# A change to a kernel

A Trainium2 kernel in Tile. Each change is traced through the code before it is run; then its result is given, and at the end why.

## The inputs

From the reference program:

~~~python
D_MODEL = 2048
BATCH = 1
SEQ = 256
DEPTH = 2
CHUNK = 64
Q_BLOCK = 128
D_MIX = D_MODEL
D_ATT = D_MIX // 2
D_SSM = D_MIX - D_ATT
N_HEADS = 8
HEAD_DV = D_ATT // N_HEADS
HEAD_DK = HEAD_DV // 2
SSM_GROUP = 16
N_GROUPS = D_SSM // SSM_GROUP
STATE = 64
N_BUCKETS = 32
MAX_DISTANCE = 128
EPS = 1e-6
NEG_INF = -1e30
D_IN = 4 * D_ATT + 2 * D_SSM
kernel_name = "hybrid_diffattn_s5_parallel_heads"
_drawn_inputs = setup_inputs
def setup_inputs(seed: int = 0) -> dict:
    key = jax.random.key(seed)
    ks = jax.random.split(key, 20)
    f32 = jnp.float32
    nrm = lambda k, shape, s: jax.random.normal(k, shape, f32) * s
    x = jax.random.normal(ks[0], (BATCH, SEQ, D_MODEL), f32)
    rel_bias = nrm(ks[1], (N_BUCKETS, N_HEADS), 0.1)
    pre_norm_g = 1.0 + nrm(ks[2], (DEPTH, D_MODEL), 0.02)
    post_norm_g = 1.0 + nrm(ks[3], (DEPTH, D_MODEL), 0.02)
    w_in = nrm(ks[4], (DEPTH, D_MODEL, D_IN), D_MODEL ** -0.5)
    lambda_q1 = nrm(ks[5], (DEPTH, HEAD_DK), 0.1)
    lambda_k1 = nrm(ks[6], (DEPTH, HEAD_DK), 0.1)
    lambda_q2 = nrm(ks[7], (DEPTH, HEAD_DK), 0.1)
    lambda_k2 = nrm(ks[8], (DEPTH, HEAD_DK), 0.1)
    subln_g = 1.0 + nrm(ks[9], (DEPTH, HEAD_DV), 0.02)
    ssm_a_re = -0.5 + nrm(ks[10], (DEPTH, N_GROUPS, STATE), 0.01)
    ssm_a_im = (math.pi * jnp.arange(STATE, dtype=f32))[None, None, :] + nrm(ks[11], (DEPTH, N_GROUPS, STATE), 0.01)
    ssm_log_dt = jax.random.uniform(ks[12], (DEPTH, N_GROUPS), f32, math.log(1e-3), math.log(1e-1))
    ssm_b_re = nrm(ks[13], (DEPTH, N_GROUPS, STATE, SSM_GROUP), (2 * SSM_GROUP) ** -0.5)
    ssm_b_im = nrm(ks[14], (DEPTH, N_GROUPS, STATE, SSM_GROUP), (2 * SSM_GROUP) ** -0.5)
    ssm_c_re = nrm(ks[15], (DEPTH, N_GROUPS, SSM_GROUP, STATE), (2 * STATE) ** -0.5)
    ssm_c_im = nrm(ks[16], (DEPTH, N_GROUPS, SSM_GROUP, STATE), (2 * STATE) ** -0.5)
    ssm_d = nrm(ks[17], (DEPTH, D_SSM), 1.0)
    w_glu = nrm(ks[18], (DEPTH, D_SSM, 2 * D_SSM), D_SSM ** -0.5)
    w_out = nrm(ks[19], (DEPTH, D_MIX, D_MODEL), D_MIX ** -0.5)
    return {"x": x, "rel_bias": rel_bias, "pre_norm_g": pre_norm_g, "post_norm_g": post_norm_g,
            "w_in": w_in, "lambda_q1": lambda_q1, "lambda_k1": lambda_k1,
            "lambda_q2": lambda_q2, "lambda_k2": lambda_k2, "subln_g": subln_g,
            "ssm_a_re": ssm_a_re, "ssm_a_im": ssm_a_im, "ssm_log_dt": ssm_log_dt,
            "ssm_b_re": ssm_b_re, "ssm_b_im": ssm_b_im, "ssm_c_re": ssm_c_re,
            "ssm_c_im": ssm_c_im, "ssm_d": ssm_d, "w_glu": w_glu, "w_out": w_out}
def setup_inputs(seed=0):
    import zlib
    import numpy as np
    out = dict(_drawn_inputs(seed))
    spreads = {}
    factors = {'subln_g': 2.802,
     'ssm_a_re': 8.0,
     'ssm_b_re': 3.039,
     'ssm_b_im': 3.097,
     'ssm_c_re': 3.063,
     'ssm_c_im': 3.01}
    for name, (base, spread) in spreads.items():
        noise = np.random.default_rng([zlib.crc32(name.encode()), seed]).standard_normal(out[name].shape)
        drawn = base * np.exp(spread * noise) if base else spread * noise
        out[name] = __import__('jax').numpy.asarray(drawn.astype(out[name].dtype))
    for name, factor in factors.items():
        out[name] = (out[name] * factor).astype(out[name].dtype)
    return out
~~~

## The kernel

This version passes the check below. Parts that the changes do not touch are left out, as marked.

~~~python
import math
from collections import deque
from contextlib import ExitStack
import concourse.bass as bass
import concourse.tile as tile
from concourse import mybir
from concourse._compat import with_exitstack
from concourse.masks import make_identity
F32 = mybir.dt.float32
F32R = mybir.dt.float32r
I32 = mybir.dt.int32
AF = mybir.ActivationFunctionType
ALU = mybir.AluOpType
AX = mybir.AxisListType
DEPTH = 2
D = 2048
HEADS = 8
NPAIR = 32
EPS = 1e-6
NK = 3.0 / 16.0
DK = math.sqrt(D)
NEG = -1e30
MAGIC = 12582912.0
SC = 70
# ... lines 25 to 27 left out
TB = 38
PG = 1
CAP = 1500.0
RES = 0.0
SA = 51
SD = 2
SB = (75, 65)
SE = (2, 2)
PB = (80, 79)
PD = (1, 1)
F0 = 7
EB = 400
W3 = 4
WB = 1
LT = 6
LB = 2
SX = 144
NA = 2
TPS = ([(0, 1024), (1024, 1024)], [(0, 512), (512, 768), (1280, 768)])
WY = 2
UB = 1500
YS = (3, 3)
GELU_C = math.sqrt(2.0 / math.pi)
BUCKET_STARTS = [0, 1, 2, 3, 4, 5, 6, 7, 8, 12, 16, 23, 32, 46, 64, 91]
COL = {"q": 0, "k": 1024, "v": 2048, "za": 3072, "u": 4096, "zs": 5120}
@with_exitstack
def hybrid_trunk(ctx: ExitStack, tc, x, rel_bias, pre_norm_g, post_norm_g, w_in, lambda_q1, lambda_k1,
# ... lines 55 to 57 left out
    V, A, P, G, SY = nc.vector, nc.scalar, nc.tensor, nc.gpsimd, nc.sync
    cp = ctx.enter_context(tc.tile_pool(name="cp", bufs=1))
    rp = ctx.enter_context(tc.tile_pool(name="rp", bufs=1))
    wp = ctx.enter_context(tc.tile_pool(name="wp", bufs=5))
    sp = ctx.enter_context(tc.tile_pool(name="sp", bufs=3))
    tp = ctx.enter_context(tc.tile_pool(name="tp", bufs=3))
    t5 = ctx.enter_context(tc.tile_pool(name="t5", bufs=2))
    ty = ctx.enter_context(tc.tile_pool(name="ty", bufs=1))
    scp = ctx.enter_context(tc.tile_pool(name="sc", bufs=1))
    st = ctx.enter_context(tc.tile_pool(name="st", bufs=2))
    pa = ctx.enter_context(tc.tile_pool(name="pa", bufs=4, space=bass.MemoryType.PSUM))
    pb = ctx.enter_context(tc.tile_pool(name="pb", bufs=4, space=bass.MemoryType.PSUM))
    dp = ctx.enter_context(tc.tile_pool(name="dp", bufs=1, space=bass.MemoryType.DRAM))
    def R(i, name, dt=F32):
        return rp.tile([128, 2048], dt, tag=f"r{i}", name=name)
    def side(name):
        return pb.tile([128, 512], F32, tag="side", name=name)
    def acc(name):
        return pa.tile([128, 512], F32, tag="acc", name=name)
    def tmp(name):
        return tp.tile([128, 256], F32, tag="tmp", name=name)
    def tmp5(name):
        return t5.tile([128, 512], F32, tag="tmp5", name=name)
    load = [0.0]
    pload = [0.0]
    def tpose(o, i, idn):
        P.transpose(o, i, idn)
        pload[0] += 0.85 * i.shape[0]
    def cost(o):
        n = 1
        for d in o.shape[1:]:
            n *= d
        load[0] += 68 + n / 0.96
        return 68 + n / 0.96
    def mm4(o, l, r, start, stop):
        n, m = r.shape[-1], l.shape[-1]
        pload[0] += max(4 * n, 512) / 2.4 / (128 // max(m, 32)) * (1.0 if m > 64 else 1.7)
        mm(o, l, r, start, stop)
    def mm(o, l, r, start, stop):
        P.matmul(o, lhsT=l, rhs=r, start=start, stop=stop, skip_group_check=True)
    def tt(o, a, b, op):
        V.tensor_tensor(o, a, b, op=op)
        return cost(o)
    def mul(o, a, b):
        return tt(o, a, b, ALU.mult)
    def stt(o, a, s, b, op0, op1):
        V.scalar_tensor_tensor(out=o, in0=a, scalar=s, in1=b, op0=op0, op1=op1)
        return cost(o)
    def ts(o, a, s1, s2, op0, op1=None):
        if op1 is None:
            V.tensor_scalar(o, a, s1, None, op0=op0)
        else:
            V.tensor_scalar(o, a, s1, s2, op0=op0, op1=op1)
        return cost(o)
    def act(o, i, f, **kw):
        A.activation(out=o, in_=i, func=f, **kw)
    ident = cp.tile([128, 128], F32, name="ident")
    ones = cp.tile([128, 128], F32, name="ones")
    eye16 = cp.tile([128, 16], F32, name="eye16")
    bias = cp.tile([128, HEADS, 256], F32, name="bias")
    prm = cp.tile([128, 50], F32, name="prm")
    apow = cp.tile([128, 2, 64, 4], F32, name="apow")
    a4s = cp.tile([128, 2, 64], F32, name="a4s")
    cf = cp.tile([128, 2, 64], F32, name="cf")
    nlam = cp.tile([128, 2], F32, name="nlam")
    rbc = cp.tile([128, 256], F32, name="rbc")
    rst = cp.tile([128, 2, 2], F32, name="rst")
    ssx = cp.tile([128, 2, 5], F32, name="ssx")
    sso = cp.tile([128, 2, 5], F32, name="sso")
    t0t = cp.tile([128, 8, 64], F32, name="t0t")
    kt = cp.tile([128, 4, 2, 64], F32, name="kt")
    tabs = dp.tile([128, 3072], F32, name="tabs")
    tab = dp.tile([8, 384], F32, name="tab")
    uds = dp.tile([128, 2048], F32, name="uds")
    xsave = dp.tile([256, D], F32, name="xsave")
# ... lines 133 to 139 left out
    for l in range(DEPTH):
        chunks += [(l, "U4", n) for n in range(4)] + [(l, "u", b) for b in range(4, 8)]
        for seg in ("q", "k"):
            chunks += [(l, seg, b) for b in range(8)]
        for n in range(2):
            for seg in ("v", "za"):
                chunks += [(l, seg, 4 * n + j) for j in range(4)]
        for seg, n in (("zs", 8), ("glu", 8), ("out", 16)):
            chunks += [(l, seg, b) for b in range(n)]
    NCH = len(chunks)
    LAYER = NCH // DEPTH
    raw = {}
    split = {}
    def emit_dma(hs):
        if hs >= 2 * NCH:
            return
        l, seg, b = chunks[hs // 2]
        h = hs % 2
        t = wp.tile([128, 1024], F32, tag="raw", name="raw")
        raw[hs] = t
        if seg in ("u", "q", "k"):
            c0 = COL[seg] + 128 * b
            src = w_in_v[l][:, 8 * h:8 * h + 8, c0:c0 + 128]
        elif seg == "glu":
            k0, c0 = 4 * (b % 2) + 2 * h, 1024 * (1 - b // 2 % 2) + 512 * (b // 4)
            src = w_glu_v[l][:, k0:k0 + 2, c0:c0 + 512]
        elif seg == "U4":
            src = w_in_v[l][:, 4 * b + 2 * h:4 * b + 2 * h + 2, COL["u"]:COL["u"] + 512]
        elif seg == "out":
            k0, c0 = 4 * (b % 4) + 2 * h, 512 * (b // 4)
            src = w_out_v[l][:, k0:k0 + 2, c0:c0 + 512]
        else:
            k0, c0 = 4 * (b % 4) + 2 * h, COL[seg] + 512 * (b // 4)
            src = w_in_v[l][:, k0:k0 + 2, c0:c0 + 512]
        tv = t.rearrange("p (k c) -> p k c", k=src.shape[1])
        if hs == 0:
            for kk in range(2):
                SY.dma_start(out=tv[:, kk], in_=src[:, kk])
        else:
            SY.dma_start(out=tv, in_=src)
    weave = deque()
    late = {}
    urgent = deque()
    def fill(budget, force=False):
        while (budget > 0 and weave) or (urgent and (force or budget > 0)):
            if urgent:
# ... lines 186 to 195 left out
    def emit_hi(hs, halves=False):
# ... lines 197 to 202 left out
        elif hs == 2 * LAYER - LB:
            hold = rp.tile([128, 2048], F32R, tag="U", name="hold")
            hi = hold[:, 0:1024]
            late[hs] = hold[:, 1024:2048]
        else:
            hi = sp.tile([128, 1024], F32R, tag="hi", name="hi")
        for p in range(1 + halves):
            c = slice(512 * p, 512 * p + 512) if halves else slice(0, 1024)
            act(hi[:, c], raw[hs][:, c], AF.Copy)
        split[hs] = (hi, None)
    def emit_lo(hs, budget, halves=False):
# ... lines 214 to 216 left out
        lo = late[hs] if hs in late else sp.tile([128, 1024], F32R, tag="lo", name="lo")
        hf = hi.bitcast(F32)
        if (weave and budget > 0) or urgent:
            budget = UB if urgent else budget
            fill(budget / 3)
            for p in range(2):
                c = slice(512 * p, 512 * p + 512)
                tt(lo[:, c], src[:, c], hf[:, c], ALU.subtract)
                fill(budget / 3)
        elif halves:
            for p in range(2):
                c = slice(512 * p, 512 * p + 512)
                tt(lo[:, c], src[:, c], hf[:, c], ALU.subtract)
        else:
            tt(lo, src, hf, ALU.subtract)
        split[hs] = (hi, lo)
    def newton_ops(o, v, n, i=0):
        y = st.tile([128, n], F32, tag=f"nwy{n}{i}", name="nwy")
        h = st.tile([128, n], F32, tag=f"nwh{n}{i}", name="nwh")
        yield ts(y.bitcast(I32), v.bitcast(I32), -0.5, float(0x5F380000), ALU.mult, ALU.add)
        yield mul(h, y, y)
        yield mul(h, h, v)
        yield stt(h, h, -10.0 / 3.0, h, ALU.add, ALU.mult)
        yield ts(v, v, 9.0 / 64.0, None, ALU.mult)
        yield stt(y, h, 5.0, y, ALU.add, ALU.mult)
        yield mul(h, y, y)
        yield mul(h, h, v)
        yield stt(o, h, -3.0, y, ALU.add, ALU.mult)
    def newton(o, v, n):
        for _ in newton_ops(o, v, n):
            pass
    S = {}
    gens = []
    starts = {}
    def at(hs, g):
        starts.setdefault(hs, []).append(g)
    waiting = {}
    def advance(g):
        waiting.pop(g, None)
        try:
            r = next(g)
            if r:
                waiting[g] = r
        except StopIteration:
            gens.remove(g)
    def run_first(hs):
        gens.extend(starts.pop(hs, []))
        for g in list(gens):
            if g not in waiting:
                advance(g)
    def run_second():
        room = 4
        again = True
        while again:
            again = False
            for g in list(gens):
                if waiting.get(g, 9) <= room:
                    room -= waiting[g]
                    advance(g)
                    again = True
    def until(key):
        while key not in S:
            yield
# ... lines 280 to 293 left out
    def params_gen():
# ... lines 295 to 309 left out
        def T(nm):
            names.setdefault(nm, len(names))
            return w[:, names[nm]]
        act(T("ar"), ps[:, 0:64], AF.Copy)
        act(T("ai"), ps[:, 64:128], AF.Copy)
        act(T("ld"), ps[:, 128:192], AF.Copy)
        act(bt[0:8, 1024:1344], ps[0:8, 192:512], AF.Copy)
        act(bt[0:8, 1344:1408], ps2[0:8, 0:64], AF.Copy)
        act(prm[:, 32:50], ps2[:, 64:82], AF.Copy)
        weave.append(params_ops(T, bt))
        SY.dma_start(out=tab, in_=bt[0:8, 1024:1408])
# ... lines 321 to 335 left out
    def both(*gs):
        gs = list(gs)
        while gs:
            for g in list(gs):
                try:
                    yield next(g)
                except StopIteration:
                    gs.remove(g)
    def params_ops(T, bt):
# ... lines 345 to 360 left out
        def trig_ops():
            t, n, r, x2, s, c = T("tt"), T("tn"), T("tr"), T("x2"), T("sn"), T("cs")
            yield ts(t, T("th"), 1.0 / (2 * math.pi), MAGIC, ALU.mult, ALU.add)
            yield ts(n, t, MAGIC, None, ALU.subtract)
# ... lines 365 to 389 left out
        def cf_ops():
            yield ts(T("nr"), pr[0], 1.0, None, ALU.subtract)
            yield mul(T("den"), T("ar"), T("ar"))
            yield mul(T("d2"), T("ai"), T("ai"))
            yield tt(T("den"), T("den"), T("d2"), ALU.add)
            V.reciprocal(out=T("den"), in_=T("den"))
            yield cost(T("den"))
            for o, p, q, op in ((0, T("nr"), pi[0], ALU.add), (1, pi[0], T("nr"), ALU.subtract)):
                yield mul(T("d2"), p, T("ar"))
                yield mul(T("d3"), q, T("ai"))
                yield tt(T("d2"), T("d2"), T("d3"), op)
                yield mul(cf[:, o], T("d2"), T("den"))
        def pow_ops():
            for e, s, o in ((1, 0, 0), (2, 1, 0), (3, 1, 1)):
                yield mul(T("p2"), pr[s], pr[o])
                yield mul(T("p3"), pi[s], pi[o])
                yield tt(pr[e], T("p2"), T("p3"), ALU.subtract)
                yield mul(T("p2"), pr[s], pi[o])
                yield mul(T("p3"), pi[s], pr[o])
                yield tt(pi[e], T("p2"), T("p3"), ALU.add)
        yield from both(cf_ops(), pow_ops())
        V.tensor_copy(a4s[:, 1], pi[3])
# ... lines 412 to 419 left out
        act(le, le, AF.Exp)
        yield tt(bt[0:2, 1794:1795], le[:, 1:2], le[:, 0:1], ALU.subtract)
        yield ts(bt[0:2, 1796:1798], ident[0:2, 0:2], bt[0:2, 1794:1795], None, ALU.mult)
        S["lam"] = True
    def prep_gen(l, slots):
        K = f"{l}"
# ... lines 426 to 442 left out
        for a in range(2):
            for hb in range(2):
# ... lines 445 to 450 left out
                for d in range(2):
                    rows = slice(64 * d, 64 * d + 64)
                    act(cmv[rows, 16 * hb:16 * hb + 16, a, 16 * d:16 * d + 16], psv[rows, :, d], AF.Copy,
                        scale=1.0 if a == 0 else -1.0)
                    act(ccv[rows, a, 16 * hb:16 * hb + 16], psv[rows, :, d], AF.Copy)
        yield from until("pw")
        while l and not S["zfree"]:
            yield
        if l == 0:
            zb = rp.tile([128, 4096], F32, tag="big", name="zb")
# ... lines 461 to 477 left out
        yield
        act(t0t, ps.rearrange("p (b q) -> p b q", b=8), AF.Copy)
        yield
        dd = tcn[:, 896:1024].rearrange("p (b c) -> p b c", b=8)
        mul(dd, eye16.unsqueeze(1).to_broadcast([128, 8, 16]), dsk[l].unsqueeze(2).to_broadcast([128, 8, 16]))
        tt(t0t[:, :, 48:64], t0t[:, :, 48:64], dd, ALU.add)
        S["cmfree" + K] = True
        if l:
# ... lines 486 to 492 left out
        for b0 in range(0, 8, nb):
# ... lines 494 to 504 left out
            for b, ps in zip(range(b0, b0 + nb), pss):
                psv = ps.rearrange("p (h a g q) -> p h a g q", h=2, a=2, g=2)
                wv = wi[b // 4].rearrange("p (b h r a q) -> p b h r a q", b=4, h=2, r=2, a=2)[:, b % 4]
                for r in range(2):
                    for g in range(2):
                        act(wv[64 * g:64 * g + 64, :, r], psv[64 * r:64 * r + 64, :, :, g], AF.Copy)
            if l and b0 == WB - 1:
                for _ in range(WY):
# ... lines 513 to 515 left out
    def z_ops(l, bv, zt, tcn):
        cfl = [cf[:, a, 32 * l:32 * l + 32] for a in range(2)]
        apl = [apow[:, a, 32 * l:32 * l + 32, :] for a in range(2)]
        for hf in range(2):
# ... lines 520 to 527 left out
            yield mul(t, bi, ci)
            yield tt(zl[:, 0], zl[:, 0], t, ALU.subtract)
            yield mul(zl[:, 1], bi, cr)
            yield mul(t, br, ci)
            yield tt(zl[:, 1], zl[:, 1], t, ALU.add)
            z0 = [zl[:, a].unsqueeze(2).to_broadcast([128, 16, 3, 16]) for a in range(2)]
            ap = [apl[a][:, ms, 0:3][:, :, ::-1].unsqueeze(3).to_broadcast([128, 16, 3, 16]) for a in range(2)]
            t = tcn[:, 0:768].rearrange("p (m e c) -> p m e c", e=3, c=16)
            yield mul(zv[:, 0, :, 0:3], z0[0], ap[0])
            yield mul(t, z0[1], ap[1])
            yield tt(zv[:, 0, :, 0:3], zv[:, 0, :, 0:3], t, ALU.subtract)
            yield mul(zv[:, 1, :, 0:3], z0[1], ap[0])
            yield mul(t, z0[0], ap[1])
            yield tt(zv[:, 1, :, 0:3], zv[:, 1, :, 0:3], t, ALU.add)
        S[f"z{l}"] = True
    def g_ops(l, ccv, tcn, gslots):
# ... lines 544 to 547 left out
        for hf in range(2):
# ... lines 549 to 555 left out
            yield mul(tg, cc[1], ap[1])
            yield tt(gv[:, :, 0], gv[:, :, 0], tg, ALU.subtract)
            yield mul(gv[:, :, 1], cc[0], ap[1])
            yield mul(tg, cc[1], ap[0])
# ... lines 560 to 563 left out
    def build(l, m):
# ... lines 565 to 571 left out
        for i in range(2):
            k = 2 * m + i
            act(S["hthi"][:, k], pss[i][:, 256 * i:256 * i + 256], AF.Copy, scale=pre_g[l][:, k:k + 1])
        for i in range(2):
            k = 2 * m + i
            stt(S["htlo"][:, k], pss[i][:, 256 * i:256 * i + 256], pre_g[l][:, k:k + 1],
                S["hthi"].bitcast(F32)[:, k], ALU.mult, ALU.subtract)
    def rstd_gen(l):
        xt = S["xt"]
        for n in range(4):
# ... lines 582 to 584 left out
            yield
        dg = tmp("dg")
        def ops():
            v = st.tile([128, 2], F32, tag="nv", name="nv")
            V.tensor_reduce(out=v, in_=ssx, axis=AX.X, op=ALU.add)
            yield 70
            yield from newton_ops(rst[:, 0], v, 2)
            yield ts(rst[:, 1], rst[:, 0], -0.5 * NK * DK, None, ALU.mult)
            yield ts(rst[:, 0], rst[:, 0], -NK * DK, None, ALU.mult)
            for t in range(2):
                yield ts(dg[:, 128 * t:128 * t + 128], ident, rst[:, 0, t:t + 1], None, ALU.mult)
            S[f"rst{l}"] = True
# ... lines 597 to 600 left out
        mm4(ps[:, 0:256], ones, dg, True, True)
        act(rbc, ps[:, 0:256], AF.Copy)
        S[f"rbc{l}"] = True
        yield
    def u_store(b0):
        cut = lambda t: t.rearrange("p (m b c) -> p m (b c)", m=4, b=8)[:, :, 64 * b0:64 * b0 + 256]
        SY.dma_start(out=cut(uds), in_=cut(S["u"]))
    def u_load(b0):
        src = uds.rearrange("(q g n) (m r) -> g m n q r", q=4, g=2, m=4)
        dst = S["U"].rearrange("p (q b) c -> p q (b c)", q=4)
        c = slice(64 * b0, 64 * b0 + 256)
        for g in range(2):
            for m in range(4):
                r = 64 * g + 16 * m
                SY.dma_start(out=dst[r:r + 16, :, c], in_=src[g, m, :, :, c])
    def toep_gen(l):
        S["t0"] = R(0, "t0").rearrange("p (j k i q c) -> p j k i q c", j=4, k=2, i=4, q=4)
        G.memset(S["t0"], 0.0)
        yield from until(f"cmfree{l}")
        yield 1
        ps = side("psu")
        for j in range(4):
            tpose(ps[:, 128 * j:128 * j + 128], t0t[:, 2 * j:2 * j + 2].rearrange("p k c -> p (k c)"), ident)
        yield
        for g in range(2):
            act(kt[:, :, g].rearrange("p j (q c) -> p j q c", q=4),
                ps.rearrange("p (j q g c) -> p j q g c", j=4, q=4, g=2)[:, :, :, g], AF.Copy)
        tv = S["t0"].rearrange("p j k i q c -> p j k i (q c)")
        yield
        for i in range(4):
            yield
            for g in range(2):
                for k in range(2):
                    SY.dma_start(out=tv[64 * g:64 * g + 16 * i + 16, :, k, i], in_=kt[64 * k + 48 - 16 * i:64 * k + 64, :, g])
        yield
    def s_gen(l):
        yield from until(f"wi{l}")
        H = rp.tile([128, 2, NPAIR, 64], F32, tag="big", name="H")
        S["H"] = H
        G.memset(H[:, :, :, 0:1], 0.0)
        U = S["U"]
        for b0 in range(0, 8, 2):
            while b0 >= 4 and not S["u2"]:
                yield
            yield 2
            pss = [side("pss") for _ in range(2)]
            for b, ps in zip((b0, b0 + 1), pss):
                wi = S[f"wi{l}"][b // 4]
                for q in range(4):
                    for a in range(2):
                        for g in range(2):
                            rows = slice(64 * g, 64 * g + 64)
                            c = 256 * a + 64 * q
                            mm4(ps[rows, c:c + 64], wi[rows, b % 4, 2 * q + a], U[rows, 8 * q + b], True, True)
            yield
            for b, ps in zip((b0, b0 + 1), pss):
                psv = ps.rearrange("p (a q c) -> p a q c", a=2, q=4)
                act(H[:, :, 4 * b:4 * b + 4, 1:64], psv[:, :, :, 0:63], AF.Copy)
        yield
        weave.append(scan_ops(l))
    def scan_ops(l):
        H = S["H"]
        ar = apow[:, 0, 32 * l:32 * l + 32, 3].unsqueeze(1).to_broadcast([128, 2, 32])
        ai = a4s[:, :, 32 * l:32 * l + 32]
        for s in range(2, 64):
            t1 = scp.tile([128, 2, 32], F32, tag="sc1", name="sc1")
            t2 = scp.tile([128, 2, 32], F32, tag="sc2", name="sc2")
            yield mul(t1, H[:, :, :, s - 1], ar) + SC
            yield mul(t2, H[:, ::-1, :, s - 1], ai)
            yield tt(t1, t1, H[:, :, :, s], ALU.add) + SC
            yield tt(H[:, :, :, s], t1, t2, ALU.add) + SC
        S[f"h{l}"] = True
    def y_gen(l, j):
        H, U = S["H"], S["U"]
# ... lines 675 to 679 left out
        py = [side("psy"), side("psz")]
        for q in range(4):
            for a in range(3):
                for k in range(2):
                    b = 2 * j + k
                    for g in range(2):
                        rows = slice(64 * g, 64 * g + 64)
                        po = py[g][64 * k:64 * k + 64, 64 * q:64 * q + 64]
                        if a < 2:
                            mm(po, H[rows, a, 4 * b + q], gc[rows, k, q, a], a == 0, False)
                        else:
                            mm(po, U[rows, 8 * q + b], S["t0"][rows, j, k, :, q], False, True)
                        pload[0] += 45
        S[f"ym{l}{j}"] = True
        yield
        yt = ty.tile([128, 1024], F32, tag="y", name="y")
        y, sq = yt[:, 0:512], yt[:, 512:1024]
        for g in range(2):
            pv = py[g][:, 0:256].rearrange("p (q i c) -> p i q c", q=4, i=4)
            cut = lambda t: t.rearrange("p (i q g c) -> p i q g c", q=4, i=4, g=2)[:, :, :, g]
            act(cut(y), pv, AF.Copy)
            act(cut(sq), pv, AF.Square, scale=math.sqrt(0.044715))
        stt(sq, sq, 1.0, y, ALU.add, ALU.mult)
# ... lines 703 to 714 left out
        yield
        hv = S["ghi"].rearrange("p (b c i) -> p i b c", b=8, i=4)[:, :, 2 * j:2 * j + 2]
        lv = S["glo"].rearrange("p (b c i) -> p i b c", b=8, i=4)[:, :, 2 * j:2 * j + 2]
        yv = pg.rearrange("p (i b c) -> p i b c", i=4, b=2)
        act(hv, yv, AF.Copy)
        tt(lv, yv, hv.bitcast(F32), ALU.subtract)
        S[f"y{l}{j}"] = True
    BLK = (slice(256, 384), slice(0, 256))
    def soft_gen(l, h):
        q, k = S["q"], S["k"]
        if h == 0:
            S["att"] = R(2, "att")
            S["as"] = st.tile([128, 3, 16], F32, tag="as", name="as")
# ... lines 728 to 734 left out
            for m in range(2):
                rows = slice(64 * m, 64 * m + 64)
                mm4(lg[m][:, o:o + n], q[rows, 256 * h + 128 * t:256 * h + 128 * t + 128], k[rows, 256 * h:256 * h + n], True, True)
        yield
        mx = st.tile([128, 4], F32, tag="mx", name="mx")
        sm = st.tile([128, 4], F32, tag="sm", name="sm")
        for m, p in enumerate((w_, e_)):
            for b, bb in enumerate((slice(128, 256), slice(0, 256))):
                V.tensor_tensor_reduce(out=p[:, BLK[b]], in0=lg[m][:, BLK[b]], in1=bias[:, h, bb], op0=ALU.add,
                                       op1=ALU.min, scale=-1.0, scalar=3e38, accum_out=mx[:, 2 * m + b:2 * m + b + 1])
                cost(p[:, BLK[b]])
        for m, p in enumerate((w_, e_)):
            for b in range(2):
                j = 2 * m + b
                act(p[:, BLK[b]], p[:, BLK[b]], AF.Exp, scale=-1.0, bias=mx[:, j:j + 1], accum_out=sm[:, j:j + 1])
        yield
        rc = s1[:, 0:2, 2 * h:2 * h + 2]
        V.reciprocal(out=rc, in_=sm.rearrange("p (m b) -> p m b", m=2))
        load[0] += 72
        cc = st.tile([128, 2], F32, tag="cc", name="cc")
        stt(cc, sm[:, 0:2], nlam[:, l:l + 1], rc[:, 1], ALU.mult, ALU.mult)
        for b in range(2):
            stt(w_[:, BLK[b]], e_[:, BLK[b]], cc[:, b:b + 1], w_[:, BLK[b]], ALU.mult, ALU.add)
        S[f"w{l}{h}"] = True
    def pv_gen(l, h):
        yield from until(f"w{l}{h}")
        v, za, s1 = S["v"], S["za"], S["as"]
        w_ = S["att"][:, 384 * (h % 4):384 * (h % 4) + 384]
        yield 1
        ps = side("pwt")
        for j in range(3):
            tpose(ps[:, 128 * j:128 * j + 128], w_[:, 128 * j:128 * j + 128], ident)
        yield
        wt = scp.tile([128, 384], F32, tag="wt", name="wt")
        act(wt, ps[:, 0:384], AF.Copy)
        yield 1
        po = side("po")
        vv = v.rearrange("p (t c) -> p t c", t=2)[:, :, 128 * h:128 * h + 128]
        mm4(po[:, 0:128], wt[:, 256:384], vv[:, 0], True, True)
        mm4(po[:, 128:256], wt[:, 0:128], vv[:, 0], True, False)
        mm4(po[:, 128:256], wt[:, 128:256], vv[:, 1], False, True)
        yield
        for b in range(2):
            j = tmp("junk")
            act(j[:, 0:128], po[:, 128 * b:128 * b + 128], AF.Square, accum_out=s1[:, 2, 2 * h + b:2 * h + b + 1])
        zv = za.rearrange("p (t c) -> p t c", t=2)[:, :, 128 * h:128 * h + 128]
        mul(zv, zv, po[:, 0:256].rearrange("p (t c) -> p t c", t=2))
        S[f"att{l}{h}"] = True
        if h % 4 == 3:
            w = slice(2 * (h - 3), 2 * (h - 3) + 8)
            sc = st.tile([128, 8], F32, tag=f"scal{h // 4}", name="scal")
            lam_init = 0.8 - 0.6 * math.exp(-0.3 * l)
            def ops():
                a = st.tile([128, 8], F32, tag="a8", name="a8")
                yield mul(a, s1[:, 2, w], s1[:, 0, w])
                yield stt(a, a, 1.0 / 128, s1[:, 0, w], ALU.mult, ALU.mult)
                yield ts(a, a, EPS, None, ALU.add)
                yield from newton_ops(sc, a, 8)
                yield stt(sc, sc, -NK * (1.0 - lam_init), s1[:, 0, w], ALU.mult, ALU.mult)
                yield mul(sc.rearrange("p (h t) -> p h t", t=2), sc.rearrange("p (h t) -> p h t", t=2),
                          rst[:, 1].unsqueeze(1).to_broadcast([128, 4, 2]))
                S[f"scal{l}{h // 4}"] = sc
            yield
            urgent.append(ops())
    def attfin_gen(l, h):
        yield from until(f"scal{l}{h // 4}")
        sc = S[f"scal{l}{h // 4}"]
        za = S["za"]
        for t in range(2):
            c = slice(1024 * t + 128 * h, 1024 * t + 128 * h + 128)
            act(za[:, c], za[:, c], AF.Copy, scale=sc[:, 2 * (h % 4) + t:2 * (h % 4) + t + 1])
        yield
        yield 1
        ps = side("psf")
        for t in range(2):
            tpose(ps[:, 128 * t:128 * t + 128], za[:, 1024 * t + 128 * h:1024 * t + 128 * h + 128], ident)
        yield
        act(S["mxhi"][:, h], ps[:, 0:256], AF.Copy, scale=subg[l])
        stt(S["mxlo"][:, h], ps[:, 0:256], subg[l], S["mxhi"].bitcast(F32)[:, h], ALU.mult, ALU.subtract)
        yield
    def evac(l, seg, b, ac):
        if seg in ("U4", "u"):
            yield from until(f"rbc{l}")
            for j, a in enumerate(ac):
                bb = j if seg == "U4" else b
                o = S["u"].rearrange("p (m b c) -> p b c m", m=4, b=8)[:, bb]
                mul(o, a[:, 0:256].rearrange("p (c m) -> p c m", m=4),
                    rbc.rearrange("p (c m) -> p c m", m=4))
        elif seg in ("q", "k"):
            stt(S[seg][:, 256 * b:256 * b + 256], ac[0][:, 0:256], 0.125 if seg == "q" else 1.0, rbc, ALU.mult, ALU.mult)
        elif seg == "v":
            for t in range(2):
                c0 = 1024 * t + 512 * (b // 4)
                act(S["v"][:, c0:c0 + 512], ac[t], AF.Copy, scale=rst[:, 0, t:t + 1])
        elif seg in ("za", "zs"):
            th = []
            for t in range(2):
                th.append(tmp5("th"))
                act(th[t], ac[t], AF.Tanh, scale=rst[:, 1, t:t + 1])
            yield
            for t in range(2):
                c0 = 1024 * t + 512 * (b // 4)
                stt(S[seg][:, c0:c0 + 512], th[t], 1.0, ac[t], ALU.add, ALU.mult)
        elif seg == "glu":
            n = b // 4
            if b % 4 == 1:
                S["th"] = [tmp5("thg") for _ in range(2)]
                for t in range(2):
                    act(S["th"][t], ac[t], AF.Tanh, scale=0.25)
                yield
                for t in range(2):
                    c0 = 1024 * t + 512 * n
                    stt(S["th"][t], S["th"][t], 1.0, S["zs"][:, c0:c0 + 512], ALU.add, ALU.mult)
            else:
                g = S["th"]
                for t in range(2):
                    stt(g[t], ac[t], rst[:, 1, t:t + 1], g[t], ALU.mult, ALU.mult)
                yield
                for p in range(2):
                    yield 1
                    ps = side("psm")
                    for i in range(2):
                        for t in range(2):
                            c = 128 * (2 * p + i)
                            tpose(ps[:, 256 * i + 128 * t:256 * i + 128 * t + 128], g[t][:, c:c + 128], ident)
                    k = 8 + 4 * n + 2 * p
                    psv = ps.rearrange("p (i c) -> p i c", i=2)
                    act(S["mxhi"][:, k:k + 2], psv, AF.Copy, scale=0.25)
                    stt(S["mxlo"][:, k:k + 2], psv, 0.25, S["mxhi"].bitcast(F32)[:, k:k + 2], ALU.mult, ALU.subtract)
        elif seg == "out":
            n = b // 4
            for t in range(2):
                j = tmp5("junk")
                act(j, ac[t], AF.Square, accum_out=sso[:, t, n:n + 1])
            if n == 3:
                for t in range(2):
                    act(S["mg"][:, t, 1536:2048], ac[t], AF.Copy, scale=-NK * DK)
                return
            for t in range(2):
                stt(S["mg"][:, t, 512 * n:512 * n + 512], ac[t], -NK * DK, S["pg"][:, 512 * n:512 * n + 512], ALU.mult, ALU.mult)
        yield
    def main(hs, only=None):
        i, h = divmod(hs, 2)
        l, seg, b = chunks[i]
        hi, lo = split[hs]
        if seg == "U4":
            if i % LAYER == 0 and h == 0:
                S["acc"] = [acc(f"ac{j}") for j in range(4)]
            hv = hi.rearrange("p (k c) -> p k c", k=2)
            lv = lo.rearrange("p (k c) -> p k c", k=2)
            def one(kk, j):
                k = 4 * b + 2 * h + kk
                o = S["acc"][j][:, 0:256]
                c = slice(128 * j, 128 * j + 128)
                mm(o, hv[:, kk, c], S["hthi"][:, k], k == 0, False)
                mm(o, hv[:, kk, c], S["htlo"][:, k], False, False)
                mm(o, lv[:, kk, c], S["hthi"][:, k], False, k == 15)
            if b == 3 and h == 1:
                for j in range(4):
                    for kk in range(2):
                        one(kk, j)
            else:
                for kk in range(2):
                    for j in range(4):
                        one(kk, j)
            done = b == 3 and h == 1
        elif seg in ("u", "q", "k"):
            if h == 0:
                S["acc"] = [side("acu") if i % LAYER == 4 else acc("ac")]
            o = S["acc"][0][:, 0:256]
            hv = hi.rearrange("p (k c) -> p k c", k=8)
            lv = lo.rearrange("p (k c) -> p k c", k=8)
            for kk in range(8):
                k = 8 * h + kk
                mm(o, hv[:, kk], S["hthi"][:, k], k == 0, False)
                mm(o, hv[:, kk], S["htlo"][:, k], False, False)
                mm(o, lv[:, kk], S["hthi"][:, k], False, k == 15)
            done = h == 1
        else:
            nb = 2 if seg == "glu" else 4
            if b % nb == 0 and h == 0:
                S["acc"] = [acc("ac0"), acc("ac1")]
            hv = hi.rearrange("p (k c) -> p k c", k=2)
            lv = lo.rearrange("p (k c) -> p k c", k=2)
            if seg == "glu":
                assert f"y{l}{(2 * b + h) % 4}" in S
                ah, al = (S[n].rearrange("p (k c) -> p k c", k=8) for n in ("ghi", "glo"))
            else:
                ah, al = (S["mxhi"], S["mxlo"]) if seg == "out" else (S["hthi"], S["htlo"])
            done = b % nb == nb - 1 and h == 1
            kl = 4 * nb - 1
            if only is not None:
                done = False
                order = ((0, only), (1, only))
            else:
                order = ((0, 0), (1, 0), (0, 1), (1, 1)) if done else ((0, 0), (0, 1), (1, 0), (1, 1))
            for kk, t in order:
                k = 4 * (b % nb) + 2 * h + kk
                o = S["acc"][t]
                c = slice(128 * t, 128 * t + 128)
                mm(o, ah[:, k, c], hv[:, kk], k == 0, False)
                mm(o, ah[:, k, c], lv[:, kk], False, False)
                mm(o, al[:, k, c], hv[:, kk], False, k == kl)
        if done:
            S["done"] = evac(l, seg, b, S["acc"])
    def norm_ops(t):
        v = st.tile([128, 1], F32, tag=f"nv{t}", name="nv")
        V.tensor_reduce(out=v, in_=sso[:, t], axis=AX.X, op=ALU.add)
        yield
        yield from newton_ops(S["rs2"][:, t:t + 1], v, 1, t)
    def rowend(t):
        j = tmp5("junk")
        act(j, S["acc"][t], AF.Square, accum_out=sso[:, t, 3:4])
        act(S["mg"][:, t, 1536:2048], S["acc"][t], AF.Copy, scale=-NK * DK)
        for _ in norm_ops(t):
            pass
    def late_mg(eng, ts=(0, 1)):
        for t in ts:
            eng.tensor_tensor(S["mg"][:, t, 1536:2048], S["mg"][:, t, 1536:2048], S["pg"][:, 1536:2048], op=ALU.mult)
    def add_ops(l, t, pieces, store):
        xt, mg = S["xt"], S["mg"]
        for c0, n in pieces:
            c = slice(c0, c0 + n)
            stt(xt[t][:, c], mg[:, t, c], S["rs2"][:, t:t + 1], xt[t][:, c], ALU.mult, ALU.add)
            if store:
                dst = out[0] if l == DEPTH - 1 else xsave
                SY.dma_start(out=dst[128 * t:128 * t + 128, c], in_=xt[t][:, c])
            yield
    def residual(l, c0, n):
        for t in range(2):
            for _ in add_ops(l, t, [(c0, n)], True):
                pass
    def hooks(l, s):
        if s == 1:
            at(cur[0], rstd_gen(l))
        if s == 8:
            S["u"] = R(0, "u")
        if s == 17:
            S["q"] = R(5, "q")
            S["k"] = R(6, "k")
        if s == 48:
            S["v"] = R(7, "v")
            S["za"] = R(1, "za")
        if s == 81:
            S["zs"] = R((3, 8)[l], "zs")
        if s == 96:
            S["mxhi"] = rp.tile([128, 16, 256], F32R, tag="hthi", name="mxhi")
            S["mxlo"] = rp.tile([128, 16, 256], F32R, tag="htlo", name="mxlo")
        if s == 104:
            S["pg"] = R(7, "pg")
            SY.dma_start(out=S["pg"], in_=post_norm_g[l].unsqueeze(0).to_broadcast([128, D]))
        if s == 112:
            S["mg"] = rp.tile([128, 2, D], F32, tag="big", name="mg")
        if s == 96 and l + 1 < DEPTH:
            S["prep"] = prep_gen(l + 1, (8, (8, 2), (4, 3)))
            at(cur[0], S["prep"])
        if s == 124:
            S["xt"] = [R(0, "xt0"), R(1, "xt1")]
            for t in range(2):
                src = x[0] if l == 0 else xsave
                SY.dma_start(out=S["xt"][t], in_=src[128 * t:128 * t + 128])
        if s == 11:
            S["U"] = rp.tile([128, NPAIR, 64], F32, tag="U", name="U")
        if s in (11, 17):
            u_store(0 if s == 11 else 4)
        if s in (12, 18):
            u_load(0 if s == 12 else 4)
        if s == 15:
            at(cur[0], s_gen(l))
        if s == 21:
            at(cur[0], toep_gen(l))
        S["u2"] = s >= 20
        S["zfree"] = s >= 113
        S["wfree"] = l > 0
        for h in range(8):
            if s == (SA + SD * h if h < 4 else SB[l] + SE[l] * (h - 4)):
                at(cur[0], soft_gen(l, h))
            if s == (63 + h if h < 4 else PB[l] + PD[l] * (h - 4)):
                at(cur[0], pv_gen(l, h))
        for j in range(4):
            if s == Y0[l] + YS[l] * j:
                at(cur[0], y_gen(l, j))
        for h in range(8):
            if s == 96 + h:
                at(cur[0], attfin_gen(l, h))
    def warm(n):
        w = acc("warm")
        for _ in range(n):
            mm(w[:, 0:128], ones, ones, True, True)
    cur = [0]
    BUDS = (2250.0, 2200.0)
    BUDL = 2100.0
    with tc.manual_schedule():
        V.memset(ones, 1.0)
        make_identity(nc, ident)
        V.memset(ssx[:, :, 4:5], EPS * D)
        V.memset(sso[:, :, 4:5], EPS * D)
        S["xt"] = [R(0, "xt0"), R(1, "xt1")]
        def load_x(n):
            for t in range(2):
                SY.dma_start(out=S["xt"][t][:, 512 * n:512 * n + 512], in_=x[0, 128 * t:128 * t + 128, 512 * n:512 * n + 512])
        act(cf[:, 0, 0:2], ones[:, 0:2], AF.Tanh)
        load_params()
        load_x(0)
        emit_dma(0)
        emit_dma(1)
        load_x(1)
        emit_dma(2)
        load_x(2)
        emit_dma(3)
        emit_dma(4)
        load_x(3)
        warm(6)
        ps = side("psg")
        P.transpose(ps[:, 0:32], S["pt"][0:32, 0:128], ident[0:32, 0:32])
        act(prm[:, 0:32], ps[:, 0:32], AF.Copy)
        warm(W1)
        at(PG, params_gen())
        at(2, prep_gen(0, (3, (1, 7), (4, 8))))
        S["done"] = None
        bal = 0.0
        for hs in range(2 * NCH):
            cur[0] = hs
            i, h = divmod(hs, 2)
            l, s = divmod(hs, 2 * LAYER)
            load[0] = pload[0] = 0.0
            if s == 0:
                if S["done"] is not None:
                    for _ in S["done"]:
                        pass
                    S["done"] = None
                if l:
                    S["rs2"] = st.tile([128, 2], F32, tag="rs2", name="rs2")
                    rowend(0)
                    for _ in add_ops(l - 1, 0, [(0, 512)], False):
                        pass
                    for q in range(hs - LB, hs):
                        main(q, 1)
                S["hthi"] = rp.tile([128, 16, 256], F32R, tag="hthi", name="hthi")
                S["htlo"] = rp.tile([128, 16, 256], F32R, tag="htlo", name="htlo")
                if l:
                    S["wfree"] = True
                    for _ in range(NA):
                        advance(S["prep"])
                    warm(W3)
                    rowend(1)
                    for _ in add_ops(l - 1, 1, [(0, 256), (256, 256)], False):
                        pass
                build(l, 0)
                if not l:
                    emit_hi(0, True)
                    emit_lo(0, 0, True)
                build(l, 1)
                if l:
                    for t in range(2):
                        SY.dma_start(out=xsave[128 * t:128 * t + 128, 0:512], in_=S["xt"][t][:, 0:512])
                    residual(l - 1, 512, 256)
                else:
                    emit_hi(1)
                    emit_lo(1, 0)
                    emit_dma(5)
                    warm(W2)
            emit_dma(hs + 6)
            if S["done"] is not None:
                gens.insert(0, S["done"])
                S["done"] = None
            hooks(l, s)
            if hs + 2 not in split:
                emit_hi(hs + 2)
            if l and 1 <= s <= 3:
                residual(l - 1, 512 * s + 256, 256)
                if s == 1:
                    late_mg(V)
                if s < 3:
                    residual(l - 1, 512 * s + 512, 256)
            run_first(hs)
            bal = min(bal, CAP) + (BUDL if not l and s >= 44 else BUDS[l]) + pload[0] - load[0] - 1130
            load[0] = 0.0
            emit_lo(hs + 2, 0 if s >= SX else min(bal, EB) if s < F0 else bal - RES)
            bal -= max(0.0, load[0] - 1130)
            held = hs in late or 2 * LAYER - LB <= hs < 2 * LAYER
            main(hs, 0 if held else None)
            pload[0] = 0.0
            run_second()
            bal += pload[0]
            if s < 6:
                build(l, s + 2)
        S["rs2"] = st.tile([128, 2], F32, tag="rs2", name="rs2")
        for t in range(2):
            if t:
                for q in range(2 * NCH - LT, 2 * NCH):
                    main(q, 1)
            rowend(t)
            late_mg(G, (t,))
            for _ in add_ops(DEPTH - 1, t, TPS[t], True):
                pass
        assert not gens and not weave and not starts, (gens, weave, starts)
_INS = ["x", "rel_bias", "pre_norm_g", "post_norm_g", "w_in", "lambda_q1", "lambda_k1", "lambda_q2", "lambda_k2",
        "subln_g", "ssm_a_re", "ssm_a_im", "ssm_log_dt", "ssm_b_re", "ssm_b_im", "ssm_c_re", "ssm_c_im", "ssm_d",
        "w_glu", "w_out"]
_OUTS = [((1, 256, 2048), "float32")]
def _onehot(np):
    o = np.zeros((32, 384), np.float32)
    for r in range(383):
        rel = r - 255
        n = abs(rel)
        b = max(i for i, s in enumerate(BUCKET_STARTS) if s <= n)
        o[b + (16 if rel > 0 else 0), r] = 1.0
    return o
def kernel(**inputs):
    import numpy as _np
    import concourse.bacc as _bacc
    import concourse.tile as _tile
    from concourse import mybir as _mybir
    from concourse.bass_utils import run_bass_kernel_spmd as _run
    nc = _bacc.Bacc("TRN2", target_bir_lowering=False, num_devices=1)
    arrays, args = {}, []
    for name in _INS:
        a = _np.ascontiguousarray(inputs[name])
        arrays[f"in_{name}_dram"] = a
        args.append(nc.dram_tensor(f"in_{name}_dram", a.shape, _mybir.dt.from_np(a.dtype), kind="ExternalInput").ap())
    a = _onehot(_np)
    arrays["in_onehot_dram"] = a
    args.append(nc.dram_tensor("in_onehot_dram", a.shape, _mybir.dt.from_np(a.dtype), kind="ExternalInput").ap())
    for i, (shape, dtype) in enumerate(_OUTS):
        dt = _mybir.dt.from_np(_np.dtype(dtype))
        args.append(nc.dram_tensor(f"out_{i}_dram", shape, dt, kind="ExternalOutput").ap())
# ... lines 1162 to 1166 left out
~~~

## The check

Each version is built for the chip and then run in the instruction-level simulator with its race detector on. The run must end, and the outputs must be finite and agree with the reference within bounds. A version can fail by a data race, a semaphore race, a deadlock, NaN or inf, wrong values, a read of memory that it has not written, or a refusal by the build. The simulator fills memory that was never written with NaN and refuses most reads of bytes that still belong to an earlier tile. Tile gives a tile its slot at its first write; tiles of one tag take their slots in the order in which the code first writes them, while other ready work may be reordered; a deadlock over slots is found when the kernel is built.

## Change 1, to the kernel above

~~~diff
--- before.py
+++ after.py
@@ -813,6 +813,12 @@
         stt(S["mxlo"][:, h], ps[:, 0:256], subg[l], S["mxhi"].bitcast(F32)[:, h], ALU.mult, ALU.subtract)
         yield
     def evac(l, seg, b, ac):
+        if seg in ("u", "q", "k"):
+            j = tmp("join")
+            act(j, ac[0][:, 256:512], AF.Copy)
+            yield
+            tt(j, ac[0][:, 0:256], j, ALU.add)
+            ac = [j]
         if seg in ("U4", "u"):
             yield from until(f"rbc{l}")
             for j, a in enumerate(ac):
@@ -904,10 +910,10 @@
             o = S["acc"][0][:, 0:256]
             hv = hi.rearrange("p (k c) -> p k c", k=8)
             lv = lo.rearrange("p (k c) -> p k c", k=8)
+            full = S["acc"][0].rearrange("p (a c) -> p a c", a=2)
             for kk in range(8):
                 k = 8 * h + kk
-                mm(o, hv[:, kk], S["hthi"][:, k], k == 0, False)
-                mm(o, hv[:, kk], S["htlo"][:, k], False, False)
+                mm(full, hv[:, kk], S["ht"][:, k], k == 0, False)
                 mm(o, lv[:, kk], S["hthi"][:, k], False, k == 15)
             done = h == 1
         else:
@@ -978,8 +984,8 @@
         if s == 81:
             S["zs"] = R((3, 8)[l], "zs")
         if s == 96:
-            S["mxhi"] = rp.tile([128, 16, 256], F32R, tag="hthi", name="mxhi")
-            S["mxlo"] = rp.tile([128, 16, 256], F32R, tag="htlo", name="mxlo")
+            mx = rp.tile([128, 16, 2, 256], F32R, tag="ht", name="mx")
+            S["mxhi"], S["mxlo"] = mx[:, :, 0], mx[:, :, 1]
         if s == 104:
             S["pg"] = R(7, "pg")
             SY.dma_start(out=S["pg"], in_=post_norm_g[l].unsqueeze(0).to_broadcast([128, D]))
@@ -995,15 +1001,15 @@
                 SY.dma_start(out=S["xt"][t], in_=src[128 * t:128 * t + 128])
         if s == 11:
             S["U"] = rp.tile([128, NPAIR, 64], F32, tag="U", name="U")
-        if s in (11, 17):
+        if s in (11, 18):
             u_store(0 if s == 11 else 4)
-        if s in (12, 18):
+        if s in (12, 19):
             u_load(0 if s == 12 else 4)
         if s == 15:
             at(cur[0], s_gen(l))
         if s == 21:
             at(cur[0], toep_gen(l))
-        S["u2"] = s >= 20
+        S["u2"] = s >= 21
         S["zfree"] = s >= 113
         S["wfree"] = l > 0
         for h in range(8):
@@ -1070,8 +1076,8 @@
                         pass
                     for q in range(hs - LB, hs):
                         main(q, 1)
-                S["hthi"] = rp.tile([128, 16, 256], F32R, tag="hthi", name="hthi")
-                S["htlo"] = rp.tile([128, 16, 256], F32R, tag="htlo", name="htlo")
+                S["ht"] = rp.tile([128, 16, 2, 256], F32R, tag="ht", name="ht")
+                S["hthi"], S["htlo"] = S["ht"][:, :, 0], S["ht"][:, :, 1]
                 if l:
                     S["wfree"] = True
                     for _ in range(NA):
~~~

### Trace

1. Hunks, in order.
- `evac`: for `u`, `q`, `k` a new `tmp("join")` tile (pool `tp`, tag `tmp`, 3 slots of [128,256] F32), an ACTIVATE copy of PSUM columns 256:512, a `yield`, an add, and `ac = [j]`.
- `main`: new view `full` [128,2,256] of the accumulator bank. Two 256-column matmuls become one 512-column matmul with rhs `S["ht"][:, k]`.
- `hooks`, s == 96: `mx` [128,16,2,256] F32R, tag `ht`, replaces tags `hthi` and `htlo`.
- `hooks`: `u_store(4)` moves 17→18, `u_load(4)` 18→19, `u2` 20→21.
- Layer start: `ht` [128,16,2,256], tag `ht`, with views `hthi` and `htlo`.

2. Space. Two tiles of 16·256·4 = 16384 bytes per partition become one of 16·2·256·4 = 32768, a net of zero. `join` uses the existing `tmp` slots. Whether some left-out line (`load_params`, `params_gen`, `prep_gen`) takes tag `hthi` or `htlo` cannot be seen; every printed use of those tags is replaced.

3. The new matmul. Stationary `hv[:, kk]` is [128,128] F32R. Moving `S["ht"][:, k]` is [128,2,256], 512 contiguous F32R elements. The output is 512 fp32, exactly one 2 KiB bank, the limit the Trainium skill gives for one matmul. The `v` path already sends 512-column F32R moving operands through `hv[:, kk]`. The operand is legal.

4. Accumulation bits. At kk = 0, h = 0, k = 0, `mm(full, ..., True, False)` clears the bank's bits and overwrites all 512 columns. Then `mm(o, lv[:, kk], S["hthi"][:, 0], False, False)` adds to columns 0:256. Middle k = 7: the full matmul adds hi·hthi to the low half and hi·htlo to the high half. At k = 15 the `lv` matmul stops the low half.
Columns 256:512 never receive `stop`. Does that matter? The skill says `last_mm` has no observable effect, and `mm` passes `skip_group_check=True`. The bits set at k = 0 make every later write add. The halves hold hi·hthi + lo·hthi and hi·htlo; their sum is the old value up to rounding order.

5. `evac` operands. `act(j, ac[0][:, 256:512], AF.Copy)` is ScalarE reading PSUM and writing SBUF. `tt(j, ac[0][:, 0:256], j, ALU.add)` is VectorE with one PSUM and one SBUF input, within the one-PSUM-input rule. Output equals in1 element for element, so in-place is safe. Could ScalarE and VectorE meet in the bank? The add reads `j`, which the copy writes, so a wait separates them. Tile also orders same-bank accesses of two engines, the matmuls included. Later code takes `a[:, 0:256]` or `ac[0][:, 0:256]` of a 256-wide tile, in bounds.

6. Timing of the extra `yield`. It yields None, so the generator is not placed in `waiting`, and `run_first` of the next half-step resumes it. `u` block 7 is chunk 7, hs 14 and 15: `main(15)` sets `done`; at 16 the copy is issued; at 17 the add and the multiply into `S["u"]`. `hooks(18)` comes after, and there `u_store(4)` reads blocks 4..7. The old 17 would have come too early, since `hooks` precedes `run_first`; the move covers it. `u_load(4)` at 19 reads `uds` after that store, and `s_gen` for b0 = 4 is held until `u2` at 21.
`u_store(0)` at 11 needs only U4 blocks 0..3, whose `evac` path has no new yield.

7. `S["u"]` and `S["t0"]` share R(0). `toep_gen` starts at 21 and memsets then; the last reader of `u` is issued at 18. Correct order, and Tile waits for the release.

8. q and k. `k` block 7 finishes in `main(47)`, is inserted at 48, and is written at 49. `soft_gen` for head 0 starts at 51, for head 7 at 81 or later in layer 0. `S["q"]` and `S["k"]` keep their names until the next layer. `ac` is the list captured when `evac` was made, so rebinding `S["acc"]` does not touch it.

9. Slots of `tmp`. `j` lives from one `run_first` to the next. Three further first writes in that gap would be needed to come back to its slot before its reader is issued. Printed `tmp` users are `dg` in `rstd_gen`, and `pv_gen` from 63 on; joins run from 10 to 49. Could a join wait long on `rbc`? `u_store(0)` at 11 follows U4's multiplies by `rbc`, so `rbc` exists by about hs 10. At most one join waits there. For `acc`, four slots: an accumulator is held one half-step longer, and a new one is taken every two half-steps. No cycle follows from the printed lines.

10. Views. `S["hthi"][:, k]` of the strided view is 256 contiguous elements. `S["mxhi"][:, k:k + 2]` is [128,2,256] at step 512, a plain 3-D pattern. `ah[:, k, c]` is a 128-column stationary. `.bitcast(F32)` keeps the element size, and bitcasts of slices already occur (`hi = hold[:, 0:1024]`). Each pattern takes its partitions from dim 0.

11. Lifetime of the merged tag. The last `ht` reader is `zs` in `main(95)`; `mx` is made at 96 and written by `attfin_gen` or the glu `evac` afterwards. At layer 1's start `main(q, 1)` reads `mxhi` and `mxlo` before `S["ht"]` is made, and `build` writes it later. Both halves of `ht` are written by `build` before any `full` matmul: `build(l, s + 2)` ends at s = 5 with k = 15, and `full` first runs at s = 8. Uninitialised reads are excluded.

12. The VectorE budget. `tt` adds 68 + 256/0.96 ≈ 335 to `load` per join, 20 per layer, and that slows the woven scan. Does `assert f"y{l}{(2 * b + h) % 4}" in S` at hs 96..99 still hold? About 13 joins fall while the scan is woven, roughly 4400 ns; with 700 to 900 ns of room per half-step the scan ends perhaps 6 to 8 half-steps later. A rough count from the printed costs puts the scan's end between 70 and 89. `Y0` and the start of `y_gen` are left out, so the margin is not computable. Not a shown failure, but the weakest point.

13. Weighing. Arithmetic, PSUM bits, operand rules and the moved store and load all follow through. The riskiest new access is `u_store(4)` reading block 7; its move to 18, after `run_first(17)`, closes it. The remaining exposure is a build-time assertion through the later scan, or an unseen use of the old tags. A pass is forecast.

Verdict before the run: it passes the check (chance of passing: 80 in 100).

### Result

The version passed the check. It also gave the right result on a Trainium2 chip.

## Why change 1 passed

A near version read memory that it had not written, or went out of bounds:

~~~text
RuntimeError: Attempt to read data for sbuf tensor u_605 (id: 76) accessed memory that's potentially conflicting with
  - xt0_118 (line 72, id: 21)
~~~

From that version to this one:

~~~diff
--- before.py
+++ after.py
@@ -1002,7 +1002,7 @@
         if s == 11:
             S["U"] = rp.tile([128, NPAIR, 64], F32, tag="U", name="U")
-        if s in (11, 17):
+        if s in (11, 18):
             u_store(0 if s == 11 else 4)
-        if s in (12, 18):
+        if s in (12, 19):
             u_load(0 if s == 12 else 4)
         if s == 15:
@@ -1010,5 +1010,5 @@
         if s == 21:
             at(cur[0], toep_gen(l))
-        S["u2"] = s >= 20
+        S["u2"] = s >= 21
         S["zfree"] = s >= 113
         S["wfree"] = l > 0
~~~

The added `yield` in `evac` makes the write of `S["u"]` for chunks of `u` one half-step later. Block 7 ends in `main(15)`, which sets `S["done"]`. Half-step 16 issues only `act(j, ac[0][:, 256:512], AF.Copy)`. The add and the multiply into `S["u"]` come in `run_first` of 17. `hooks(l, s)` runs before `run_first(hs)`, so a store at `s == 17` would be written ahead of that multiply. `if s in (11, 18):` puts `u_store(4)`, which reads blocks 4 to 7, after it.

The near version kept 17. There `S["u"] = R(0, "u")` takes the slot that `xt0` used, and the block 7 columns (likely the bytes refused) had not yet been written as `u`. That matches the message: a read of `u_605` meets bytes of `xt0_118`. Tile orders conflicting accesses as the code writes them, so no semaphore can repair a read written before its write. That rule comes from the code order and the message.

Before the change the multiply was issued in 16, so a store at 17 was safe. `u_store(0)` stays at 11 because `U4` takes no join. The load at 19 and `u2` at 21 keep their distance from the store.

The split product is sound: k = 0 clears the whole bank and writes all 512 columns, and both halves are summed before use.

The trace in hindsight. The forecast was right. Step 6 decided it: it placed the block 7 multiply at 17, after the hooks, and said that the old 17 "would have come too early", which is exactly the near version's failure.

Step 12 has a false figure: "perhaps 6 to 8 half-steps later". From its own 4400 ns and 700 to 900 ns, the delay is about 4.9 to 6.3. Its room per half-step and the end "between 70 and 89" were guesses, and `Y0` is not printed.

The pass settles the doubt over the `assert` on `y`, the unseen uses of tags `hthi` and `htlo`, and the `tmp` slots. The missing `stop` on columns 256:512 did no harm in the simulator or on the chip.

To carry over. When a `yield` is added to a generator that writes a buffer, find the half-step in which the last write is now issued, and check that every reader tied to a fixed step number, such as a store in `hooks`, is written after it.
